# A change to a kernel

A Trainium2 kernel in raw Bass for eight cores. Each change is traced through the code before it is run; then its result is given, and at the end why.

## The inputs

From the reference program:

~~~python
D_MODEL = 1024
BATCH = 4
SEQ = 4096
DEPTH = 1
CHUNK = 64
Q_BLOCK = 128
N_HEADS = 8
HEAD_DIM = 64
V_DIM = 2 * HEAD_DIM
QK_WIDTH = N_HEADS * 2 * HEAD_DIM
ATTN_WIDTH = N_HEADS * V_DIM
CONV_CH = D_MODEL
CONV_WIDTH = 31
D_FF = 4 * D_MODEL
ROPE_THETA = 10000.0
LN_EPS = 1e-5
DEEPNORM_ALPHA = (2.0 * DEPTH) ** 0.25
DEEPNORM_BETA = (8.0 * DEPTH) ** -0.25
SPLIT_SIZES = (QK_WIDTH, QK_WIDTH, ATTN_WIDTH, 2 * CONV_CH, 2 * D_MODEL)
SPLIT_POINTS = tuple(int(v) for v in np.cumsum(SPLIT_SIZES)[:-1])
def setup_inputs(seed: int = 0) -> dict:
    key = jax.random.key(seed)
    ks = jax.random.split(key, 32)
    L, D = DEPTH, D_MODEL
    f32 = jnp.float32
    def nrm(k, shape, scale):
        return jax.random.normal(k, shape, f32) * scale
    x = jax.random.normal(ks[0], (BATCH, SEQ, D), f32)
    offset = jax.random.randint(ks[1], (BATCH, 1), 0, 1024, dtype=jnp.int32)
    positions = (offset + jnp.arange(SEQ, dtype=jnp.int32)[None, :]).astype(jnp.int32)
    s_in = D ** -0.5
    w_q = nrm(ks[2], (L, D, QK_WIDTH), s_in)
    w_k = nrm(ks[3], (L, D, QK_WIDTH), s_in)
    w_v = nrm(ks[4], (L, D, ATTN_WIDTH), s_in * DEEPNORM_BETA)
    w_glu = nrm(ks[5], (L, D, 2 * CONV_CH), s_in)
    w_gate = nrm(ks[6], (L, D, 2 * D), s_in)
    w_in = jnp.concatenate([w_q, w_k, w_v, w_glu, w_gate], axis=-1)
    return {
        "x": x,
        "positions": positions,
        "w_in": w_in,
        "b_glu": nrm(ks[7], (L, 2 * CONV_CH), 0.02),
        "b_gate": nrm(ks[8], (L, 2 * D), 0.02),
        "lambda_q1": nrm(ks[9], (L, HEAD_DIM), 0.1),
        "lambda_k1": nrm(ks[10], (L, HEAD_DIM), 0.1),
        "lambda_q2": nrm(ks[11], (L, HEAD_DIM), 0.1),
        "lambda_k2": nrm(ks[12], (L, HEAD_DIM), 0.1),
        "subln_g": 1.0 + nrm(ks[13], (L, V_DIM), 0.02),
        "dw_kernel": nrm(ks[14], (L, CONV_WIDTH, CONV_CH), CONV_WIDTH ** -0.5),
        "dw_bias": nrm(ks[15], (L, CONV_CH), 0.02),
        "conv_ln_g": 1.0 + nrm(ks[16], (L, CONV_CH), 0.02),
        "conv_ln_b": nrm(ks[17], (L, CONV_CH), 0.02),
        "w_pw2": nrm(ks[18], (L, CONV_CH, D), CONV_CH ** -0.5 * DEEPNORM_BETA),
        "b_pw2": nrm(ks[19], (L, D), 0.02),
        "w_out": nrm(ks[20], (L, D, D), D ** -0.5 * DEEPNORM_BETA),
        "ln1_g": 1.0 + nrm(ks[21], (L, D), 0.02),
        "ln1_b": nrm(ks[22], (L, D), 0.02),
        "w_ff1": nrm(ks[23], (L, D, D_FF), D ** -0.5),
        "w_ff2": nrm(ks[24], (L, D_FF, D), D_FF ** -0.5 * DEEPNORM_BETA),
        "ln2_g": 1.0 + nrm(ks[25], (L, D), 0.02),
        "ln2_b": nrm(ks[26], (L, D), 0.02),
    }
~~~

## The kernel

This version passes the check below. Parts that the changes do not touch are left out, as marked.

~~~python
import math
import numpy as np
from contextlib import ExitStack
import concourse.bass as bass
import concourse.mybir as mybir
from concourse.bass_utils import run_bass_kernel_spmd
F32 = mybir.dt.float32
BF16 = mybir.dt.bfloat16
I32 = mybir.dt.int32
AF = mybir.ActivationFunctionType
ALU = mybir.AluOpType
AX = mybir.AxisListType
D = 1024
KC = 8
SEQ = 4096
NB = 32
NO = 16
H = 8
TOK = 2048
LN_EPS = 1e-5
ALPHA = 2.0 ** 0.25
LAM_INIT = 0.8 - 0.6 * math.exp(0.0)
NPV = 120
NCB = 408
BIG = 2.0 ** 127
NPR = 4480
PI = math.pi
NRB = 4
NA = 4
NT = 3
NG = 4
NP = 5
NW = 5
class Chain:
    def __init__(self, eng, sem):
        self.eng, self.sem, self.n = eng, sem, 0
    def mark(self, ins):
        ins.then_inc(self.sem, 1)
        self.n += 1
    def hold(self):
        self.eng.wait_ge(self.sem, self.n)
class Batch:
    def __init__(self, h, j, slots, first, last, n):
        self.h, self.j, self.slots = h, j, slots
        self.first, self.last = first, last
        self.n = n
        self.buf = n % 2
        self.jj = h * NO + j
def make_batches():
    heads, n = [], 0
    for h in range(H):
        out = []
        for j in range(NO):
            cuts = [list(range(s, min(s + 4, 2 * j + 2))) for s in range(0, 2 * j + 2, 4)]
            for i, slots in enumerate(cuts):
                out.append(Batch(h, j, slots, i == 0, i == len(cuts) - 1, n))
                n += 1
        heads.append(out)
    return heads
class Unit:
    def __init__(self, u, kind, h, i, index):
        self.u, self.kind, self.h, self.i, self.index = u, kind, h, i, index
        self.bank = 6 + u % 2
class Slot:
    def __init__(self, b):
        self.b, self.pieces = b, []
    def done(self, kind):
        return [u for u, half in self.pieces if half and u.kind == kind]
# ... lines 69 to 93 left out
def declare(nc, es):
# ... lines 95 to 117 left out
    k.P8 = es.enter_context(nc.psum_tensor("P8", [128, 8, 512], F32))
    class Region:
        def __init__(self, base):
            self.at = base
        def put(self, name, shape, dtype):
            size = int(np.prod(shape[1:])) * (2 if dtype == BF16 else 4)
            t = nc.alloc_sbuf_tensor_at(name, shape, dtype, offset=self.at)
            self.at += (size + 31) // 32 * 32
            return t
        def several(self, n, name, shape, dtype):
            return [self.put("%s%d" % (name, i), shape, dtype) for i in range(n)]
# ... lines 129 to 217 left out
    r = Region(xn_at)
    k.pr = r.put("pr", [128, 4096], F32)
    k.W = r.several(3, "W", [128, 8, 512], BF16)
    assert r.at <= stage
# ... lines 222 to 225 left out
    r = Region(ra_at)
    k.xo = r.several(2, "xo", [128, D], F32)
    assert r.at <= kq_at
    r = Region(late)
# ... lines 230 to 232 left out
    r = Region(kq_at)
    k.h1 = [r.put("h1_0", [128, 4, D], F32)]
    k.h1b = [r.put("h1b0", [128, D], BF16)]
    assert r.at <= late
    r = Region(pt_end)
    k.h1.append(r.put("h1_1", [128, 4, D], F32))
    k.h1b.append(r.put("h1b1", [128, D], BF16))
    k.h1T = r.put("h1T", [128, KC, 512], BF16)
    k.bst = r.several(2, "bst", [128, 2, 6], F32)
    k.bmv = r.several(2, "bmv", [128, 4], F32)
    k.s = {name: nc.alloc_semaphore(name) for name in (
# ... lines 244 to 251 left out
        "s_gate s_sg s_merge "
        "s_mix s_res1 s_var s_std s_ln1 s_h1b s_ff1 s_relu s_hid s_ff2 s_res2 s_ln2 "
        "s_dve").split()}
    return k
def own_tokens(k, kk, tg):
    return k.xo_bf[:, kk, tg * 512:(tg + 1) * 512]
def phase_tokens(k, kk, hf, t):
    return k.xo_bf[:, kk, hf * 1024:(hf + 1) * 1024].rearrange("p (j q n) -> p q j n", q=8, n=16)[:, 4 * t:4 * t + 4]
def block_tokens(k, kk, tb):
    j = tb // 2
    if tb % 2:
        return k.xo_bf[:, kk, j * 128:(j + 1) * 128]
    return k.xn[j // 4][:, kk, (j % 4) * 128:(j % 4 + 1) * 128]
def step(u):
    return u // 4 % 2, 4 * (u // 8) + u % 4
def group_cut(k, e):
    return k.cq[e // 4 % 2][:, 4 * (e % 4):4 * (e % 4) + 4, :]
def by_block(half, tl):
    return half.rearrange("p (q j n) -> p j q n", q=8, n=16)[:, 4 * tl:4 * tl + 4]
def in_blocks(cols):
    return cols.rearrange("p (j q n) -> p j q n", q=8, n=16)
def raw_cut(k, n):
    tg, c = n // KC, n % KC
    return by_block(k.cm[:, c, tg // 2 * 1024:(tg // 2 + 1) * 1024], tg % 2)
def key_block(sl):
    return 3 * (sl // 2) + 2 * (sl % 2)
def program_sp(k):
# ... lines 279 to 284 left out
    def spread(u):
        hf, c = step(u)
        sp.wait_ge(s["s_us"], u + 1)
        rows = k.ud[hf, c * 128:(c + 1) * 128, :]
        sp.dma_start(out=rows, in_=k.ust[u % 2][:, :, :, :].rearrange("p q j n -> p (q j n)")
                     ).then_inc(s["d_ud%d" % (u % 2)], 16)
        sp.wait_ge(s["d_ud%d" % (u % 2)], 16 * (u // 2 + 1))
        if u >= 3:
            sp.wait_ge(s["s_conv"], 2 * (u - 2))
        sp.dma_start(out=k.U2[u % 3][:, :, :], in_=rows.rearrange("(g c) (q f) -> (c q) g f", c=16, q=8)
                     ).then_inc(s["d_u2%d" % (u % 3)], 16)
    def gather(m):
        hf, c = step(2 * m)
        rows = k.zd[hf, c * 128:(c + 2) * 128, :]
        sp.wait_ge(s["s_y"], 4 * (m + 1))
        sp.dma_start(out=rows.rearrange("(g c) (p f) -> (c p) g f", c=16, p=8), in_=k.cq[m % 2][:, :, :]
                     ).then_inc(s["d_zd"], 16)
        sp.wait_ge(s["d_zd"], 16 * (m + 1))
        if hf:
            sp.wait_ge(s["s_wm"], c + 2)
        sp.dma_start(out=k.cm[:, c:c + 2, hf * 1024:(hf + 1) * 1024],
                     in_=rows.rearrange("(c p) f -> p c f", p=128)).then_inc(s["d_cr"], 16)
# ... lines 307 to 312 left out
    def turn_kq(g):
        h = g // 4
        sp.wait_ge(s["s_qk"], 8 * (g + 1))
        if g == 4:
            sp.wait_ge(s["s_pw2"], 32)
        if h >= 2:
            sp.wait_ge(s["s_score"], k.batches_to[h - 1])
        sp.dma_start_transpose(out=k.KQ[h % 2][:, 12 * (g % 4):12 * (g % 4) + 12, :],
                               in_=k.kq[g % 2][:, :, :].rearrange("p a d -> p (a d)")).then_inc(s["d_kq%d" % (g % 2)], 16)
    def turn_att(h, lo, hi):
        sp.wait_ge(s["s_att16"], NO * h + hi)
        if h:
            sp.wait_ge(s["s_merge"], 4 * h)
        sp.dma_start_transpose(out=k.attT[:, lo * 128:hi * 128].rearrange("p (j t) -> p j t", t=128),
                               in_=k.att16[h % 2][:, lo:hi, :].rearrange("p j d -> p (j d)")
                               ).then_inc(s["d_att" if h < H - 1 else "d_at%d" % (lo // 4)], 16)
    def load_w(q):
        b = q % NW
        if q >= NW:
            tg, r = (q - NW) // 16, (q - NW) % 16
            if r < 8:
                sp.wait_ge(s["s_ff1"], 32 * tg + 4 * (r + 1))
            else:
                sp.wait_ge(s["s_ff2"], 8 * tg + r - 7)
        sp.dma_start(out=k.W[b][:, :, :].rearrange("p a n -> p (a n)"), in_=k.wfb[q % 16]).then_inc(s["d_w%d" % b], 16)
    def turn_h1(tb):
        sp.wait_ge(s["s_h1b"], tb + 1)
        if tb % 4 == 0 and tb:
            sp.wait_ge(s["s_ff1"], 8 * tb)
        sp.dma_start_transpose(out=k.h1T[:, :, (tb % 4) * 128:(tb % 4 + 1) * 128],
                               in_=k.h1b[tb % 2][:, :]).then_inc(s["d_h1T%d" % (tb % 2)], 16)
    for h in range(H):
        if h >= 2:
# ... lines 346 to 349 left out
    sp.wait_ge(s["s_rope"], NB * H)
    sp.dma_start(out=k.pr[:, :], in_=k.prow[0:1, 128:4224].broadcast_to([128, 4096])).then_inc(s["d_pr"], 16)
    sp.wait_ge(s["d_pre"], 256)
    for q in range(3):
        load_w(q)
    for tg in range(4):
# ... lines 356 to 359 left out
    for tb in range(4):
        turn_h1(tb)
    for tg in range(4):
# ... lines 363 to 367 left out
    for tbl in range(4):
        sp.wait_ge(s["d_y%d" % tbl], 64)
def load_wgl(k, u):
    if u >= NG:
        k.nc.gpsimd.wait_ge(k.s["s_glu"], 3 * (u + 1))
    k.nc.gpsimd.dma_start(out=k.wgl[u % NG][:, :, :].rearrange("p k n -> p (k n)"), in_=k.w_glu[u]
                          ).then_inc(k.s["d_wgl%d" % (u % NG)], 16)
def load_xt(k, tg):
    k.nc.gpsimd.dma_start(
        out=k.xo_bf[:, :, tg * 512:(tg + 1) * 512],
        in_=k.xoT[:, tg * 512:(tg + 1) * 512].rearrange("(k p) n -> p k n", p=128),
    ).then_inc(k.s["d_xt%d" % tg], 16)
def load_xh(k, hf):
    k.nc.gpsimd.dma_start(
        out=k.xh_bf[:, :, :], in_=k.xhT[:, hf * 256:(hf + 1) * 256].rearrange("(k p) n -> p k n", p=128),
    ).then_inc(k.s["d_xh"], 16)
def load_wqkv(k, h):
    hb = h % 2
    k.nc.gpsimd.dma_start(out=k.wqkv[hb][:, :, :].rearrange("p k n -> p (k n)"), in_=k.w_qkv[h]).then_inc(k.s["d_wqkv%d" % hb], 16)
def load_wg(k, h):
    k.nc.gpsimd.dma_start(out=k.wg[:, :, :].rearrange("p k n -> p (k n)"), in_=k.w_gate[h]).then_inc(k.s["d_wg"], 16)
def program_pool(k, units, slots):
# ... lines 390 to 407 left out
    def squares(e):
        cut = group_cut(k, e)
        po.wait_ge(s["s_y"], e + 1)
        if e >= 2:
            po.wait_ge(s["s_stat"], e - 1)
        po.tensor_tensor(out=k.ysq[e % 2][:, :, :], in0=cut, in1=cut, op=ALU.mult).then_inc(s["s_ysq"], 1)
    def center(n):
        tg, c = n // KC, n % KC
        po.wait_ge(s["d_cr"], 16 * (8 if tg // 2 else 6))
        po.wait_ge(s["s_bc"], 2 * (tg // 2) + 1)
        if n >= NT:
            po.wait_ge(s["s_z"], n - NT + 1)
        po.tensor_tensor(out=in_blocks(k.t1[n % NT][:, :]), in0=raw_cut(k, n), in1=by_block(k.bmean[:, :], tg % 2),
                         op=ALU.subtract).then_inc(s["s_t0"], 1)
# ... lines 422 to 462 left out
    def rope(u):
        p, tb, g = u.index, u.i, u.index // 8
        cs = slice(0, 4) if tb % 2 else slice(2, 4)
        RA = k.ra[p % NRB][:, :].rearrange("p (c t d) -> p c t d", c=4, t=2)
        RB = k.rb[p % NRB][:, :].rearrange("p (c t d) -> p c t d", c=4, t=2)
        lo = 3 * (tb % 8 // 2) + tb % 2
        hi = lo + 1 + tb % 2
        QK = k.kq[g % 2][:, lo:hi, :].rearrange("p a (c t d) -> p (a c) t d", c=2, t=2)
# ... lines 471 to 473 left out
        po.tensor_tensor(out=QK[:, :, 0, :], in0=RA[:, cs, 0, :], in1=RB[:, cs, 1, :], op=ALU.subtract)
        po.tensor_tensor(out=QK[:, :, 1, :], in0=RB[:, cs, 0, :], in1=RA[:, cs, 1, :], op=ALU.add).then_inc(s["s_qk"], 1)
    def root(b):
        rs = k.rs[b.jj % NA]
        po.wait_ge(s["s_nrm"], b.jj + 1)
        mark(po.tensor_scalar(out=rs[:, 1:2], in0=rs[:, 0:1], scalar1=1.0 / 128.0, scalar2=LN_EPS, op0=ALU.mult, op1=ALU.add))
        po.tensor_tensor(out=rs[:, 2:3], in0=rs[:, 1:2], in1=cst[:, 3:4], op=ALU.pow).then_inc(s["s_rs"], 1)
    own = Chain(po, s["s_pool"])
    def mark(ins):
        own.mark(ins)
        own.hold()
# ... lines 485 to 524 left out
    def load_xo(tb):
        if tb >= 2:
            po.wait_ge(s["s_res1"], 2 * (tb - 1))
        po.dma_start(out=k.xo[tb % 2][:, :], in_=k.xown[tb * 128:(tb + 1) * 128, :]).then_inc(s["d_xo%d" % (tb % 2)], 16)
    def store(tb):
        po.wait_ge(s["s_ln2"], tb + 1)
        po.dma_start(out=k.y[tb * 128:(tb + 1) * 128, :], in_=k.h1[tb // 4 % 2][:, tb % 4, :]).then_inc(s["d_y%d" % (tb % 4)], 16)
    po.wait_ge(s["s_qk"], NB * H)
    for tb in range(6):
        load_xo(tb)
    for tg in range(4):
        for tb in range(4 * tg + 6, min(4 * tg + 10, 16)):
            load_xo(tb)
        for tb in range(4 * tg, 4 * tg + 4):
            store(tb)
def program_pe(k, units, slots):
    pe, s, P8 = k.nc.tensor, k.s, k.P8
    def glu(u):
        hf, c = step(u)
        pe.wait_ge(s["d_wgl%d" % (c % NG)], 16 * (c // NG + 1))
        for t in range(3):
# ... lines 546 to 554 left out
            for part in range(2):
                for kk in range(KC):
                    rhs = k.xh_bf[:, kk, :] if t == 2 else phase_tokens(k, kk, hf, t)
                    bank = P8[:, 2 * part + g % 2, 0:n]
                    if t < 2:
                        bank = bank.rearrange("p (q j n) -> p q j n", q=4, n=16)
                    mm = pe.matmul(bank, k.wgl[c % NG][:, kk, part * 128:(part + 1) * 128], rhs,
                                   start=(kk == 0), stop=(kk == KC - 1))
            mm.then_inc(s["s_glu"], 1)
    def conv(u):
        hf, c = step(u)
        pe.wait_ge(s["s_wm"], c + 1)
        pe.wait_ge(s["d_u2%d" % (u % 3)], 16 * (u // 3 + 1))
        for b in range(2):
            if u >= 1:
                pe.wait_ge(s["s_y"], 2 * u - 1 + b)
            for gi in range(4):
                rows = k.U2[u % 3][:, 4 * b + gi, :].rearrange("p (j n) -> p j n", n=20)
                out = P8[:, 4 + b, gi * 128:(gi + 1) * 128].rearrange("p (j n) -> p j n", n=16)
                for m in range(5):
                    mm = pe.matmul(out, k.Wm[c % 4][:, 4 * b + gi, m, :], rows[:, :, 4 - m:20 - m], start=(m == 0),
                                   stop=(m == 4))
            mm.then_inc(s["s_conv"], 1)
    def stats(u):
        cols = slice(128 * step(u)[0], 128 * step(u)[0] + 128)
        for e in (2 * u, 2 * u + 1):
            cut = group_cut(k, e)
            pe.wait_ge(s["s_y"], e + 1)
            for gi in range(4):
                pe.matmul(P8[:, 6, cols], k.oneb[:, :], cut[:, gi, :], start=(e == 0 and gi == 0), stop=False,
                          skip_group_check=True)
            pe.wait_ge(s["s_ysq"], e + 1)
            for gi in range(4):
                mm = pe.matmul(P8[:, 7, cols], k.oneb[:, :], k.ysq[e % 2][:, gi, :], start=(e == 0 and gi == 0),
                               stop=False, skip_group_check=True)
            mm.then_inc(s["s_stat"], 1)
    def spread(hf):
        if hf == 0:
            pe.wait_ge(s["s_u"], 48)
        for i in range(2):
# ... lines 595 to 597 left out
            for q in range(8):
                for part in range(3):
                    mm = pe.matmul(P8[:, 2 * i + q // 4, q % 4 * 128:q % 4 * 128 + 128],
                                   k.first[:, q:q + 1].to_broadcast([128, 128]), k.parts[i][:, part, :],
                                   start=(q % 4 == 0 and part == 0), stop=False, skip_group_check=True)
            mm.then_inc(s["s_spread"], 1)
    def pw2(o):
        tg, dc = o // KC, o % KC
# ... lines 606 to 612 left out
        for c in range(KC):
            mm = pe.matmul(P8[:, o % 4, :], k.wpw[:, c, dc * 128:(dc + 1) * 128], k.zT[tg % 2][:, c, :],
                           start=(c == 0), stop=(c == KC - 1))
        mm.then_inc(s["s_pw2"], 1)
    for u in range(2 * KC):
        glu(u)
        if u >= 2:
            conv(u - 2)
        if u >= 3:
            stats(u - 3)
    conv(14)
    stats(13)
    conv(15)
    stats(14)
    spread(0)
    stats(15)
    pe.wait_ge(s["s_norm"], 2)
    def unit(u, half):
        if half == 0:
            if u.kind == "proj" and u.i == 0:
                pe.wait_ge(s["d_wqkv%d" % (u.h % 2)], 16 * (u.h // 2 + 1))
            if u.kind == "gate" and u.i == 0:
                pe.wait_ge(s["d_wg"], 16 * (u.h + 1))
            if u.u >= 2:
                before = units[u.u - 2]
                pe.wait_ge(s["s_rope" if before.kind == "proj" else "s_sg"], before.index + 1)
        for kk in range(4 * half, 4 * half + 4):
            if u.kind == "proj":
                c0 = 0 if u.i % 2 else 128
                mm = pe.matmul(P8[:, u.bank, c0:384], block_tokens(k, kk, u.i), k.wqkv[u.h % 2][:, kk, c0:384],
                               start=(kk == 0), stop=(kk == KC - 1))
            else:
                part = u.i % 2
                mm = pe.matmul(P8[:, u.bank, :], k.wg[:, kk, part * 128:(part + 1) * 128], own_tokens(k, kk, u.i // 2),
                               start=(kk == 0), stop=(kk == KC - 1))
        if half:
            mm.then_inc(s["s_proj" if u.kind == "proj" else "s_gate"], 1)
    turned = 0
    def scores(b):
        nonlocal turned
        g = 4 * b.h + (2 * b.j + 1) // 8
        while turned <= g:
            pe.wait_ge(s["d_kq%d" % (turned % 2)], 16 * (turned // 2 + 1))
            turned += 1
        if b.n >= 2:
            pe.wait_ge(s["s_exp"], b.n - 1)
        else:
            pe.wait_ge(s["s_cm2"], 32)
        KQ = k.KQ[b.h % 2]
        for c in range(2):
            for i, sl in enumerate(b.slots):
                mm = pe.matmul(P8[:, 2 * b.buf + c, i * 128:(i + 1) * 128], KQ[64 * c:64 * c + 64, key_block(sl), :],
                               KQ[64 * c:64 * c + 64, 3 * b.j + 1, :], start=True, stop=True)
        mm.then_inc(s["s_score"], 1)
    def values(b):
        pt = k.PT[b.n % NP]
        if b.last:
            pe.wait_ge(s["s_msk"], b.jj + 1)
        else:
            pe.wait_ge(s["s_exp"], b.n + 1)
        if b.first and b.jj >= 2:
            pe.wait_ge(s["s_nrm"], b.jj - 1)
        if b.first and b.j == 0:
            pe.wait_ge(s["s_rope"], NB * (b.h + 1))
            if b.h < 2:
                pe.wait_ge(s["s_ones"], b.h + 1)
        for c in range(2):
            for i, sl in enumerate(b.slots):
                mm = pe.matmul(P8[:, 4 + b.jj % 2, c * 129:(c + 1) * 129], pt[:, c, i * 128:(i + 1) * 128],
                               k.VX[b.h % 2][:, sl, 0:129], start=(b.first and c == 0 and i == 0), stop=False,
                               skip_group_check=True)
        mm.then_inc(s["s_pv"], 1)
    def mix(tg):
        if tg == 0:
            pe.wait_ge(s["d_wout"], 16)
            pe.wait_ge(s["s_merge"], 4 * (H - 1) + 1)
            pe.wait_ge(s["s_sg"], 8 * H)
        else:
            pe.wait_ge(s["s_merge"], 4 * H)
            if tg >= 2:
                pe.wait_ge(s["s_res2"], 8 * (tg - 1))
        for i in range(8):
            tb, hf = 4 * tg + i // 2, i % 2
            if i >= 4:
                pe.wait_ge(s["s_res1"], 8 * tg + i - 3)
            if tg == 0 and i == 2:
                pe.wait_ge(s["s_nrm"], H * NO)
            for c in range(KC):
                mm = pe.matmul(P8[:, 4 + (i + 2) % 4, :], k.cm[:, c, tb * 128:(tb + 1) * 128],
                               k.Wout[:, c, hf * 512:(hf + 1) * 512], start=(c == 0), stop=(c == KC - 1))
            mm.then_inc(s["s_mix"], 1)
    for u in units[:NB]:
        if u.i == 8:
            spread(1)
        if u.i % 8 == 0:
            pe.wait_ge(s["d_xn%d" % (u.i // 8)], 16)
        unit(u, 0)
        unit(u, 1)
    for o in range(32):
        pw2(o)
    scores(slots[0].b)
    scores(slots[1].b)
    for n in range(0, len(slots), 2):
        if n + 2 < len(slots):
            scores(slots[n + 2].b)
            scores(slots[n + 3].b)
        for u, half in slots[n].pieces + slots[n + 1].pieces:
            unit(u, half)
        values(slots[n].b)
        values(slots[n + 1].b)
    mix(0)
    def ff1(tg):
        pe.wait_ge(s["d_h1T0"], 32 * (tg + 1))
        pe.wait_ge(s["d_h1T1"], 32 * (tg + 1))
        if tg == 0:
            pe.wait_ge(s["s_exp"], k.batches_to[H])
        for f in range(32):
            n, q = tg * 32 + f, tg * 16 + f // 4
            if f % 4 == 0:
                pe.wait_ge(s["d_w%d" % (q % NW)], 16 * (q // NW + 1))
            if f >= 4:
                pe.wait_ge(s["s_relu"], n - 3)
            elif f == 0 and tg:
                pe.wait_ge(s["s_res2"], 8 * tg - 4)
            for c in range(KC):
                mm = pe.matmul(P8[:, f % 4, :], k.W[q % NW][:, c, (f % 4) * 128:(f % 4 + 1) * 128], k.h1T[:, c, :],
                               start=(c == 0), stop=(c == KC - 1))
            mm.then_inc(s["s_ff1"], 1)
    def ff2(tg, hf):
        if hf == 0:
            pe.wait_ge(s["s_relu"], 32 * (tg + 1))
        elif tg < 3:
            pe.wait_ge(s["s_res1"], 8 * (tg + 2))
        else:
            pe.wait_ge(s["s_res2"], 8 * tg)
        if tg == 3 and hf == 1:
            for g8 in range(4):
                q = 16 * tg + 12 + g8
                pe.wait_ge(s["d_w%d" % (q % NW)], 16 * (q // NW + 1))
            for tbl in range(4):
                for g8 in range(4):
                    for fl in range(8):
                        mm = pe.matmul(P8[:, 4 * hf + tbl, :], k.hidT[:, 8 * g8 + fl, tbl * 128:(tbl + 1) * 128],
                                       k.W[(16 * tg + 12 + g8) % NW][:, fl, :], start=(g8 == 0 and fl == 0),
                                       stop=(g8 == 3 and fl == 7))
                mm.then_inc(s["s_ff2"], 1)
            return
        for g8 in range(4):
            q = tg * 16 + 8 + hf * 4 + g8
            pe.wait_ge(s["d_w%d" % (q % NW)], 16 * (q // NW + 1))
            pe.wait_ge(s["s_hid"], 32 * tg + 8 * g8 + 8)
            for tbl in range(4):
                for fl in range(8):
                    mm = pe.matmul(P8[:, 4 * hf + tbl, :], k.hidT[:, 8 * g8 + fl, tbl * 128:(tbl + 1) * 128], k.W[q % NW][:, fl, :],
                                   start=(g8 == 0 and fl == 0), stop=(g8 == 3 and fl == 7))
            mm.then_inc(s["s_ff2"], 1)
    for tg in range(4):
        ff1(tg)
        if tg < 3:
            mix(tg + 1)
        ff2(tg, 0)
        ff2(tg, 1)
def program_act(k, units, slots):
    ac, s, P8, cst, pv = k.nc.scalar, k.s, k.P8, k.cst, k.pv
    def gate(u):
        c = step(u)[1]
        for t in range(3):
            g = 3 * u + t
            n = 256 if t == 2 else 512
            ac.wait_ge(s["s_glu"], g + 1)
            if g >= 2:
                ac.wait_ge(s["s_u"], g - 1)
            ac.activation(out=k.sgb[g % 2][:, 0:n], in_=P8[:, 2 + g % 2, 0:n], func=AF.Sigmoid, bias=pv[:, 8 + c:9 + c],
                          scale=1.0).then_inc(s["s_sig"], 1)
    def tables():
        ac.wait_ge(s["s_cst"], 1)
        for i, dst in enumerate((k.sinT, k.cosT)):
            ac.wait_ge(s["s_ang"], i + 1)
            ac.activation(out=dst[:, :, :], in_=k.ang2[:, :, :], func=AF.Sin, bias=cst[:, 0:1],
                          scale=1.0).then_inc(s["s_trig"], 1)
        ac.wait_ge(s["s_lam"], 1)
        ac.activation(out=k.lamc[:, 2:4], in_=k.lamc[:, 0:2], func=AF.Exp, bias=cst[:, 0:1],
                      scale=1.0).then_inc(s["s_lexp"], 1)
    def root(hf):
        ac.wait_ge(s["s_norm"], hf + 1)
        ac.activation(out=k.msq[:, :], in_=k.msq[:, :], func=AF.Sqrt, bias=cst[:, 2:3], scale=1.0).then_inc(s["s_sqrt"], 1)
    def spread(hf):
        for i, dst in enumerate((k.bmean, k.brstd)):
            ac.wait_ge(s["s_spread"], 2 * hf + i + 1)
            if hf:
                ac.wait_ge(s["s_t1" if i else "s_t0"], 16)
            ac.copy(out=dst[:, :].rearrange("p (b n) -> p b n", b=2), in_=P8[:, 2 * i:2 * i + 2, :]).then_inc(s["s_bc"], 1)
    def silu(n):
        tg, c = n // KC, n % KC
        if tg >= 2:
            ac.wait_ge(s["s_pw2"], 8 * (tg - 1))
        ac.wait_ge(s["s_t1"], n + 1)
        ac.activation(out=k.zT[tg % 2][:, c, :], in_=k.t1[n % NT][:, :], func=AF.Silu,
                      bias=pv[:, 112 + c:113 + c], scale=pv[:, 104 + c:105 + c]).then_inc(s["s_z"], 1)
    def pointwise(o):
        tg, dc = o // KC, o % KC
        ac.wait_ge(s["s_pw2"], o + 1)
        ac.activation(out=k.cm[:, dc, tg * 512:(tg + 1) * 512], in_=P8[:, o % 4, :], func=AF.Identity,
                      bias=k.pvh[:, 16 + dc:17 + dc], scale=0.5).then_inc(s["s_cm2"], 1)
    ac.wait_ge(s["d_init"], 80)
    tables()
    for u in range(2 * KC):
        gate(u)
        if u == 14:
            root(0)
    spread(0)
    root(1)
    for n in range(16):
        silu(n)
    spread(1)
    for o in range(8):
        pointwise(o)
    for n in range(16, 32):
        silu(n)
        pointwise(n - 8)
    for o in range(24, 32):
        pointwise(o)
    def exponential(b):
        n = len(b.slots) * 128
        ac.wait_ge(s["s_score"], b.n + 1)
        if b.n >= NP:
            ac.wait_ge(s["s_pv"], b.n - NP + 1)
        ac.activation(out=k.PT[b.n % NP][:, :, 0:n], in_=P8[:, 2 * b.buf:2 * b.buf + 2, 0:n], func=AF.Exp, bias=cst[:, 0:1],
                      scale=0.125).then_inc(s["s_exp"], 1)
    def sigmoid(u):
        part, c = u.i % 2, 8 * (u.i % 2) + u.h
        if u.h < H - 1:
            dst = k.sC if part else k.sA
            if u.index >= 2:
                ac.wait_ge(s["s_merge"], u.index // 2)
        else:
            dst = k.sl[u.i]
            if u.i == 0:
                ac.wait_ge(s["s_proj"], NB * H)
                ac.wait_ge(s["d_kq0"], 16 * 2 * H)
                ac.wait_ge(s["d_kq1"], 16 * 2 * H)
        ac.wait_ge(s["s_gate"], u.index + 1)
        ac.activation(out=dst[:, :], in_=P8[:, u.bank, :], func=AF.Tanh, bias=k.pvh[:, c:c + 1],
                      scale=0.5).then_inc(s["s_sg"], 1)
    for n in range(0, len(slots), 2):
        exponential(slots[n].b)
        exponential(slots[n + 1].b)
        if n >= 2:
            for u in slots[n - 2].done("gate") + slots[n - 1].done("gate"):
                sigmoid(u)
    for u in slots[-2].done("gate") + slots[-1].done("gate"):
        sigmoid(u)
    def std(n):
        ac.wait_ge(s["s_var"], n + 1)
        ac.activation(out=k.bmv[n % 2][:, 2:3], in_=k.bmv[n % 2][:, 1:2], func=AF.Sqrt, bias=cst[:, 2:3],
                      scale=1.0).then_inc(s["s_std"], 1)
    def ln1(tg):
        for r in range(5):
            tb = 4 * tg + r
            if r < 4:
                std(ln_place(1, tb))
            if r >= 1:
                ac.wait_ge(s["s_ln1"], tb)
                if tb - 1 >= 2:
                    ac.wait_ge(s["d_h1T%d" % ((tb - 1) % 2)], 16 * ((tb - 1) // 2))
                ac.copy(out=k.h1b[(tb - 1) % 2][:, :], in_=k.h1[tg % 2][:, r - 1, :]).then_inc(s["s_h1b"], 1)
    def relu(tg, f):
        n = 32 * tg + f
        ac.wait_ge(s["s_ff1"], n + 1)
        if n >= 4:
            ac.wait_ge(s["s_hid"], n - 3)
        ac.activation(out=k.hr[f % 4][:, :], in_=P8[:, f % 4, :], func=AF.Relu, bias=cst[:, 0:1],
                      scale=1.0).then_inc(s["s_relu"], 1)
    ln1(0)
    for tg in range(4):
        for f in range(32):
            relu(tg, f)
            if tg >= 1 and f % 6 == 2 and f // 6 < 4:
                std(ln_place(2, 4 * (tg - 1) + f // 6))
        if tg < 3:
            ln1(tg + 1)
    for r in range(4):
        std(ln_place(2, 12 + r))
def program_dve(k, units, slots):
    ve, s, P8, pv = k.nc.vector, k.s, k.P8, k.pv
    own = Chain(ve, s["s_dve"])
    def tables():
        ve.wait_ge(s["s_cst"], 1)
        own.mark(ve.tensor_copy(out=k.posf[:, :], in_=k.posi[:, :]))
        c1 = 6.28125
        c2 = 2 * PI - c1
        own.hold()
        own.mark(ve.tensor_tensor(out=k.ang[:, :, :], in0=k.posf[:, :].unsqueeze(2).broadcast_to([128, NB, 32]),
                                  in1=k.invf[:, :].unsqueeze(1).to_broadcast([128, NB, 32]), op=ALU.mult))
        for i in range(2):
            if i == 1:
                own.mark(ve.tensor_scalar(out=k.ang[:, :, :], in0=k.ang[:, :, :], scalar1=0.5 * PI, scalar2=None, op0=ALU.add))
            own.hold()
            own.mark(ve.tensor_scalar(out=k.angi[:, :, :], in0=k.ang[:, :, :], scalar1=1.0 / (2 * PI), scalar2=None,
                                      op0=ALU.mult))
            own.hold()
            own.mark(ve.tensor_copy(out=k.angn[:, :, :], in_=k.angi[:, :, :]))
            own.hold()
            if i == 1:
                ve.wait_ge(s["s_trig"], 1)
            own.mark(ve.scalar_tensor_tensor(out=k.ang2[:, :, :], in0=k.angn[:, :, :], scalar=-c1, in1=k.ang[:, :, :],
                                             op0=ALU.mult, op1=ALU.add))
            own.hold()
            own.mark(ve.scalar_tensor_tensor(out=k.ang2[:, :, :], in0=k.angn[:, :, :], scalar=-c2, in1=k.ang2[:, :, :],
                                             op0=ALU.mult, op1=ALU.add))
            own.hold()
            ve.tensor_scalar(out=k.ang2[:, :, :], in0=k.ang2[:, :, :], scalar1=-3.141592, scalar2=3.141592,
                             op0=ALU.max, op1=ALU.min).then_inc(s["s_ang"], 1)
        ve.tensor_tensor(out=k.lq[:, 0:64], in0=k.pr0[:, 128:192], in1=k.pr0[:, 192:256], op=ALU.mult)
        own.mark(ve.tensor_tensor(out=k.lq[:, 64:128], in0=k.pr0[:, 256:320], in1=k.pr0[:, 320:384], op=ALU.mult))
        own.hold()
        ve.reduce_sum(out=k.lamc[:, 0:1], in_=k.lq[:, 0:64], axis=AX.X)
        ve.reduce_sum(out=k.lamc[:, 1:2], in_=k.lq[:, 64:128], axis=AX.X).then_inc(s["s_lam"], 1)
        ve.tensor_scalar(out=k.sg04[:, :], in0=k.pr0[:, 0:128], scalar1=0.5 * (1.0 - LAM_INIT), scalar2=None, op0=ALU.mult)
        ve.tensor_scalar(out=k.pvh[:, :], in0=pv[:, 16:40], scalar1=0.5, scalar2=None, op0=ALU.mult)
        ve.wait_ge(s["s_lexp"], 1)
        own.mark(ve.tensor_tensor(out=k.lamc[:, 4:5], in0=k.lamc[:, 2:3], in1=k.lamc[:, 3:4], op=ALU.subtract))
        own.hold()
        ve.tensor_scalar(out=k.lamc[:, 5:6], in0=k.lamc[:, 4:5], scalar1=-1.0, scalar2=-LAM_INIT, op0=ALU.mult,
                         op1=ALU.add).then_inc(s["s_consts"], 1)
    def taps(c):
        if c >= 4:
            ve.wait_ge(s["s_conv"], 2 * (c + 1))
        for b in range(2):
            mm = ve.tensor_tensor(
                out=k.Wm[c % 4][:, 4 * b:4 * b + 4, :, :].rearrange("p g m (c q) -> p (g m) c q", q=8),
                in0=k.dwl[c][:, b * 160:(b + 1) * 160].rearrange("p (a q) -> p a q", q=8).unsqueeze(2).to_broadcast([128, 20, 16, 8]),
                in1=k.mask16[:, :].unsqueeze(1).unsqueeze(3).to_broadcast([128, 20, 16, 8]), op=ALU.mult)
        mm.then_inc(s["s_wm"], 1)
    def glu(u):
        hf, c = step(u)
        rows = k.ust[u % 2][:, :, :, :].rearrange("p q j n -> p (q j) n")
        if u >= 2:
            ve.wait_ge(s["d_ud%d" % (u % 2)], 16 * (u // 2))
        for t in range(3):
            g = 3 * u + t
            n = 256 if t == 2 else 512
            out = rows[:, :, 0:4] if t == 2 else rows[:, 32 * t:32 * t + 32, 4:20]
            w = 4 if t == 2 else 16
            ve.wait_ge(s["s_sig"], g + 1)
            ve.scalar_tensor_tensor(out=out, in0=P8[:, g % 2, 0:n].rearrange("p (r n) -> p r n", n=w),
                                    scalar=pv[:, c:c + 1],
                                    in1=k.sgb[g % 2][:, 0:n].rearrange("p (r n) -> p r n", n=w),
                                    op0=ALU.add, op1=ALU.mult).then_inc(s["s_u"], 1)
        ve.wait_ge(s["s_u"], 3 * u + 3)
        first = k.ust[u % 2][:, :, 0, 0:4]
        ve.tensor_scalar(out=first, in0=first, scalar1=1.0 if hf else k.hv[:, 0:1], scalar2=None,
                         op0=ALU.mult).then_inc(s["s_us"], 1)
    def bias(e):
        c, b, m = step(e // 2)[1], e % 2, e // 4
        ve.wait_ge(s["s_conv"], e + 1)
        if e % 4 == 0 and m >= 2:
            ve.wait_ge(s["d_zd"], 16 * (m - 1))
            ve.wait_ge(s["s_stat"], 4 * (m - 1))
        ve.tensor_tensor(out=group_cut(k, e), in0=P8[:, 4 + b, :].rearrange("p (g t) -> p g t", t=128),
                         in1=pv[:, 40 + 8 * c + 4 * b:44 + 8 * c + 4 * b].unsqueeze(2).broadcast_to([128, 4, 128]),
                         op=ALU.add).then_inc(s["s_y"], 1)
    def norm(hf):
        cols = slice(128 * hf, 128 * hf + 128)
        ve.wait_ge(s["s_stat"], 32 if hf else 24)
        if hf:
            ve.wait_ge(s["s_spread"], 2)
        own.mark(ve.tensor_copy(out=k.mean[:, :], in_=P8[:, 6, cols]))
        own.hold()
        own.mark(ve.tensor_tensor(out=k.msq[:, :], in0=P8[:, 6, cols], in1=k.mean[:, :], op=ALU.mult))
        own.hold()
        ve.tensor_tensor(out=k.msq[:, :], in0=P8[:, 7, cols], in1=k.msq[:, :], op=ALU.subtract).then_inc(s["s_norm"], 1)
    def split(i, table):
        out = k.parts[i]
        own.mark(ve.tensor_copy(out=out[:, 0, :], in_=table[:, :]))
        for part in range(1, 3):
            own.hold()
            own.mark(ve.tensor_tensor(out=table[:, :], in0=table[:, :], in1=out[:, part - 1, :], op=ALU.subtract))
            own.hold()
            last = ve.tensor_copy(out=out[:, part, :], in_=table[:, :])
            if part == 1:
                own.mark(last)
        last.then_inc(s["s_parts"], 1)
    def deviation(hf):
        ve.wait_ge(s["s_sqrt"], hf + 1)
        own.mark(ve.reciprocal(out=k.rstd[:, :], in_=k.msq[:, :]))
        own.hold()
        split(1, k.rstd)
    def scale(n):
        tg = n // KC
        ve.wait_ge(s["s_t0"], n + 1)
        if n % 16 == 0:
            ve.wait_ge(s["s_bc"], 2 * (tg // 2) + 2)
        t1 = in_blocks(k.t1[n % NT][:, :])
        ve.tensor_tensor(out=t1, in0=t1, in1=by_block(k.brstd[:, :], tg % 2), op=ALU.mult).then_inc(s["s_t1"], 1)
    ve.wait_ge(s["d_init"], 80)
    tables()
# ... lines 1010 to 1035 left out
    def rope(u):
        p, h, tb = u.index, u.h, u.i
        c0 = 0 if tb % 2 else 128
        nco = 4 if tb % 2 else 2
        cs = slice(4 - nco, 4)
        pps = P8[:, u.bank, :]
        T = pps[:, c0:256].rearrange("p (c t d) -> p c t d", c=nco, t=2)
        cosb = k.cosT[:, tb, :].unsqueeze(1).unsqueeze(1).to_broadcast([128, nco, 2, 32])
        sinb = k.sinT[:, tb, :].unsqueeze(1).unsqueeze(1).to_broadcast([128, nco, 2, 32])
        RA = k.ra[p % NRB][:, :].rearrange("p (c t d) -> p c t d", c=4, t=2)
        RB = k.rb[p % NRB][:, :].rearrange("p (c t d) -> p c t d", c=4, t=2)
# ... lines 1047 to 1051 left out
        ve.tensor_copy(out=k.VX[h % 2][:, tb, 0:128], in_=pps[:, 256:384])
        if p >= NRB:
            ve.wait_ge(s["s_qk"], p - NRB + 1)
        ve.tensor_tensor(out=RA[:, cs], in0=T, in1=cosb, op=ALU.mult)
        ve.tensor_tensor(out=RB[:, cs], in0=T, in1=sinb, op=ALU.mult).then_inc(s["s_rope"], 1)
    def mask(b):
        n = len(b.slots) * 128
        pt = k.PT[b.n % NP][:, :, n - 256:n]
        ve.wait_ge(s["s_exp"], b.n + 1)
        ve.tensor_tensor(out=pt, in0=pt, in1=k.cmask[:, :].unsqueeze(1).to_broadcast([128, 2, 256]),
                         op=ALU.min).then_inc(s["s_msk"], 1)
    def difference(b):
        bank, st, d, A, rs = P8[:, 4 + b.jj % 2, :], k.nst[b.jj % 2], k.dd[b.jj % 2], k.Aj[b.jj % NA], k.rs[b.jj % NA]
        ve.wait_ge(s["s_pv"], b.n + 1)
        own.mark(ve.reciprocal(out=st[:, 0:2], in_=bank[:, 0:258].rearrange("p (c v) -> p c v", c=2)[:, :, 128]))
        own.hold()
        own.mark(ve.tensor_tensor(out=st[:, 2:3], in0=st[:, 1:2], in1=k.lamc[:, 5:6], op=ALU.mult))
        own.mark(ve.tensor_scalar(out=d[:, :], in0=bank[:, 0:128], scalar1=st[:, 0:1], scalar2=None, op0=ALU.mult))
        own.hold()
        own.mark(ve.scalar_tensor_tensor(out=A[:, :], in0=bank[:, 129:257], scalar=st[:, 2:3], in1=d[:, :],
                                         op0=ALU.mult, op1=ALU.add))
        own.hold()
        ve.scalar_tensor_tensor(out=k.junk[:, :], in0=A[:, :], scalar=1.0, in1=A[:, :], op0=ALU.mult, op1=ALU.mult,
                                accum_out=rs[:, 0:1]).then_inc(s["s_nrm"], 1)
    def normed(b):
        if b.j == 0 and b.h >= 2:
            ve.wait_ge(s["d_att"], 16 * (b.h - 1))
        ve.wait_ge(s["s_rs"], b.jj + 1)
        ve.scalar_tensor_tensor(out=k.att16[b.h % 2][:, b.j, :], in0=k.Aj[b.jj % NA][:, :], scalar=k.rs[b.jj % NA][:, 2:3],
                                in1=k.sg04[:, :], op0=ALU.mult, op1=ALU.mult).then_inc(s["s_att16"], 1)
    def merge(h, tg):
        sl = slice(tg * 512, (tg + 1) * 512)
        A, C = (k.sA, k.sC) if h < H - 1 else (k.sl[2 * tg], k.sl[2 * tg + 1])
        if h < H - 1:
            ve.wait_ge(s["d_att"], 16 * (h + 1))
        else:
            ve.wait_ge(s["d_at%d" % tg], 16)
        ve.wait_ge(s["s_sg"], 8 * h + 2 * tg + 2)
        ve.scalar_tensor_tensor(out=A[:, :], in0=A[:, :], scalar=1.0, in1=k.attT[:, sl], op0=ALU.add, op1=ALU.mult)
        own.mark(ve.scalar_tensor_tensor(out=C[:, :], in0=C[:, :], scalar=1.0, in1=k.cm[:, h, sl], op0=ALU.add, op1=ALU.mult))
        own.hold()
        ve.tensor_tensor(out=k.cm[:, h, sl], in0=A[:, :], in1=C[:, :], op=ALU.add).then_inc(s["s_merge"], 1)
    for i in range(16):
        scale(i)
        rope(units[2 * i])
        rope(units[2 * i + 1])
    for n in range(16, 32):
        scale(n)
    diff, norm, ready = None, [], []
    for n, slot in enumerate(slots):
        b = slot.b
        if b.last:
            mask(b)
        for u in slot.done("proj"):
            rope(u)
        if diff is not None:
            difference(diff)
            norm.append((n + 2, diff))
        diff = b if b.last else None
        while norm and norm[0][0] <= n:
            normed(norm.pop(0)[1])
        while ready and ready[0][0] <= n:
            merge(*ready.pop(0)[1])
        ready += [(n + 2, (u.h, u.i // 2)) for u in slot.done("gate") if u.i % 2]
    difference(diff)
    for _, b in norm:
        normed(b)
    normed(diff)
    for _, unit in ready:
        merge(*unit)
    ve.wait_ge(s["d_pr"], 16)
    def stats(n, row):
        st, mv = k.bst[n % 2], k.bmv[n % 2]
        ve.bn_stats(out=st[:, 0, :], in_=row[:, 0:512])
        own.mark(ve.bn_stats(out=st[:, 1, :], in_=row[:, 512:1024]))
        own.hold()
        ve.bn_aggr(out=mv[:, 0:2], in_=st[:, :, :].rearrange("p a b -> p (a b)")).then_inc(s["s_var"], 1)
    def normalize(n, row, g, b, done):
        mv = k.bmv[n % 2]
        ve.wait_ge(s["s_std"], n + 1)
        own.mark(ve.reciprocal(out=mv[:, 3:4], in_=mv[:, 2:3]))
        own.mark(ve.scalar_tensor_tensor(out=row, in0=row, scalar=mv[:, 0:1], in1=g, op0=ALU.subtract, op1=ALU.mult))
        own.hold()
        ve.scalar_tensor_tensor(out=row, in0=row, scalar=mv[:, 3:4], in1=b, op0=ALU.mult, op1=ALU.add).then_inc(done, 1)
    def ln1(tg):
        for r in range(5):
            if r < 4:
                tb = 4 * tg + r
                ve.wait_ge(s["d_xo%d" % (tb % 2)], 16 * (tb // 2 + 1))
                if tg >= 2:
                    ve.wait_ge(s["d_y%d" % r], 16 * (tg - 1))
                for hf in range(2):
                    hs = slice(hf * 512, (hf + 1) * 512)
                    ve.wait_ge(s["s_mix"], 2 * tb + hf + 1)
                    mm = ve.scalar_tensor_tensor(out=k.h1[tg % 2][:, r, hs], in0=k.xo[tb % 2][:, hs], scalar=ALPHA,
                                                 in1=P8[:, 4 + (2 * r + hf + 2) % 4, :], op0=ALU.mult, op1=ALU.add)
                    mm.then_inc(s["s_res1"], 1)
                ve.wait_ge(s["s_res1"], 2 * tb + 2)
                stats(ln_place(1, tb), k.h1[tg % 2][:, r, :])
            if r >= 1:
                normalize(ln_place(1, 4 * tg + r - 1), k.h1[tg % 2][:, r - 1, :], k.pr[:, 0:1024], k.pr[:, 1024:2048],
                          s["s_ln1"])
    def res2(tg, hf, r):
        hs = slice(hf * 512, (hf + 1) * 512)
        if tg == 3 and hf == 1:
            ve.wait_ge(s["s_ff2"], 8 * tg + 4 + r + 1)
        elif r == 0:
            ve.wait_ge(s["s_ff2"], 8 * tg + 4 * hf + 4)
        ve.scalar_tensor_tensor(out=k.h1[tg % 2][:, r, hs], in0=k.h1[tg % 2][:, r, hs], scalar=ALPHA, in1=P8[:, 4 * hf + r, :],
                                op0=ALU.mult, op1=ALU.add).then_inc(s["s_res2"], 1)
    def stats2(tg, r):
        ve.wait_ge(s["s_res2"], 8 * tg + 4 + r + 1)
        stats(ln_place(2, 4 * tg + r), k.h1[tg % 2][:, r, :])
    def normalize2(tg, r):
        normalize(ln_place(2, 4 * tg + r), k.h1[tg % 2][:, r, :], k.pr[:, 2048:3072], k.pr[:, 3072:4096], s["s_ln2"])
    def hidden(tg, f):
        hr = k.hr[f % 4][:, :]
        ve.wait_ge(s["s_relu"], tg * 32 + f + 1)
        ve.tensor_tensor(out=k.hidT[:, f, :], in0=hr, in1=hr, op=ALU.mult).then_inc(s["s_hid"], 1)
    ln1(0)
    for tg in range(4):
        for f in range(32):
            hidden(tg, f)
            if tg >= 1 and f % 3 == 2 and f // 3 < 9:
                i = f // 3
                if i % 2 == 0 and i < 8:
                    stats2(tg - 1, i // 2)
                if i % 2 == 1:
                    normalize2(tg - 1, i // 2)
        if tg < 3:
            ln1(tg + 1)
        for r in range(4):
            res2(tg, 0, r)
        if tg < 3:
            for r in range(4):
                res2(tg, 1, r)
    for r in range(4):
        res2(3, 1, r)
        stats2(3, r)
        normalize2(3, r)
def ln_place(which, tb):
    tg, r = tb // 4, tb % 4
    if which == 1:
        return r if tg == 0 else 4 + 8 * (tg - 1) + r
    return 8 + 8 * tg + r if tg < 3 else 28 + r
def build_program():
    nc = bass.Bass("TRN2", target_bir_lowering=False)
    es = ExitStack()
    k = declare(nc, es)
    heads = make_batches()
    units, slots = make_slots(heads)
    k.batches_to = [sum(len(bs) for bs in heads[:h]) for h in range(H + 1)]
    program_sp(k)
    program_pool(k, units, slots)
    program_pe(k, units, slots)
    program_act(k, units, slots)
    program_dve(k, units, slots)
    return nc
def token_order():
    return np.arange(128).reshape(16, 8).T.reshape(-1)
def core_out(out, core):
    b, half = core // 2, core % 2
    idx = np.concatenate([(2 * j + half) * 128 + token_order() for j in range(NO)])
    return out[b][idx]
def make_in_maps(inp):
    x = np.asarray(inp["x"], dtype=np.float32)
    positions = np.asarray(inp["positions"]).astype(np.int32)
    f = lambda k: np.ascontiguousarray(np.asarray(inp[k], dtype=np.float32)[0])
    w_in, w_pw2, w_out = f("w_in"), f("w_pw2"), f("w_out")
    def tiles(*bases):
        parts = [w_in[:, b:b + 1024].reshape(KC, 128, 8, 128) for b in bases]
        return np.ascontiguousarray(np.stack(parts, axis=3).transpose(2, 1, 0, 3, 4).reshape(8, 128, KC * 128 * len(bases)))
    w_qkv, w_glu, w_gate = tiles(0, 1024, 2048), tiles(3072, 4096), tiles(5120, 6144)
    w_ff = np.concatenate([
        f("w_ff1").reshape(8, 128, 8, 512).transpose(2, 1, 0, 3).reshape(8, 128, 4096),
        f("w_ff2").reshape(4, 8, 128, 2, 512).transpose(3, 0, 2, 1, 4).reshape(8, 128, 4096)])
    col = lambda v, n: np.asarray(v, dtype=np.float32).reshape(n, 128).T
    grp = lambda v: np.repeat(np.asarray(v, dtype=np.float32).reshape(64, 16).T, 8, axis=0)
    pvec = np.concatenate([
        col(inp["b_glu"][0], 16), col(inp["b_gate"][0], 16), col(inp["b_pw2"][0], 8),
        grp(inp["dw_bias"][0]), col(inp["conv_ln_g"][0], 8), col(inp["conv_ln_b"][0], 8)], axis=1).astype(np.float32)
    assert pvec.shape == (128, NPV)
    dwk = np.asarray(inp["dw_kernel"], dtype=np.float32)[0]
    dwl = np.zeros((8, 16, 64, 5, 8), dtype=np.float32)
    for q in range(8):
        for m in range(5):
            for p in range(8):
                lag = 8 * m + p - q
                if 0 <= lag < 31:
                    dwl[q, :, :, m, p] = dwk[30 - lag].reshape(64, 16).T
    dwl = np.ascontiguousarray(dwl.transpose(1, 0, 2, 3, 4).reshape(128, 8, 320))
    prow = np.concatenate([
        np.asarray(inp[k], dtype=np.float32).reshape(-1) for k in
        ["subln_g", "ln1_g", "ln1_b", "ln2_g", "ln2_b", "lambda_q1", "lambda_k1", "lambda_q2", "lambda_k2"]
    ]).reshape(1, NPR).astype(np.float32)
    order = token_order()
    late = order >= 64
    maps = []
    for core in range(8):
# ... lines 1251 to 1269 left out
        cblk[:, 16:144] = np.tile(np.eye(8) / 1024.0, (16, 16))
# ... lines 1271 to 1277 left out
def kernel(**inputs):
    maps = make_in_maps(inputs)
    nc = build_program()
    res = run_bass_kernel_spmd(nc, maps, core_ids=list(range(8)))
    out = np.zeros((4, SEQ, D), dtype=np.float32)
    for core in range(8):
        b, half = core // 2, core % 2
        yc = np.asarray(res.results[core]["y"], dtype=np.float32)
        for j in range(NO):
            g = 2 * j + half
            out[b, g * 128 + token_order()] = yc[j * 128:(j + 1) * 128]
    return out
~~~

## The check

Each version is built for the chip and then run in the instruction-level simulator with its race detector on. The run must end, and the outputs must be finite and agree with the reference within bounds. A version can fail by a data race, a semaphore race, a deadlock, NaN or inf, wrong values, a read of memory that it has not written, or a refusal by the build. The simulator fills memory that was never written with NaN and refuses most reads of bytes that still belong to an earlier tile. The race detector takes semaphore waits and drains, with what follows from them, as order. Queue order serves between TensorE's matmuls and transposes, except in the row-tile case below; on another engine it does not order a compute instruction's write after an earlier compute instruction's read, whatever the distance. It also counts as data races, when nothing orders them, two engines on one PSUM bank and 32-partition quadrant, reads included; two matmuls from different row tiles of one tiling mode into one bank and quadrant; and two Pool instructions in which different Q7 cores both read or both write the same 16 partitions, the cores being counted from each operand's start partition. A wait on an engine's compute instruction covers its earlier compute instructions. Most reads of SBUF or PSUM bytes last written under another tensor's name are refused, padding included.

## Change 1, to the kernel above

~~~diff
--- before.py
+++ after.py
@@ -766,9 +766,10 @@
                     mm = pe.matmul(P8[:, 4 * hf + tbl, :], k.hidT[:, 8 * g8 + fl, tbl * 128:(tbl + 1) * 128], k.W[q % NW][:, fl, :],
                                    start=(g8 == 0 and fl == 0), stop=(g8 == 3 and fl == 7))
             mm.then_inc(s["s_ff2"], 1)
+    mix(1)
     for tg in range(4):
         ff1(tg)
-        if tg < 3:
+        if 0 < tg < 3:
             mix(tg + 1)
         ff2(tg, 0)
         ff2(tg, 1)
@@ -866,16 +867,18 @@
         ac.wait_ge(s["s_var"], n + 1)
         ac.activation(out=k.bmv[n % 2][:, 2:3], in_=k.bmv[n % 2][:, 1:2], func=AF.Sqrt, bias=cst[:, 2:3],
                       scale=1.0).then_inc(s["s_std"], 1)
+    def cast(tb):
+        ac.wait_ge(s["s_ln1"], tb + 1)
+        if tb >= 2:
+            ac.wait_ge(s["d_h1T%d" % (tb % 2)], 16 * (tb // 2))
+        ac.copy(out=k.h1b[tb % 2][:, :], in_=k.h1[tb // 4 % 2][:, tb % 4, :]).then_inc(s["s_h1b"], 1)
     def ln1(tg):
         for r in range(5):
             tb = 4 * tg + r
             if r < 4:
                 std(ln_place(1, tb))
             if r >= 1:
-                ac.wait_ge(s["s_ln1"], tb)
-                if tb - 1 >= 2:
-                    ac.wait_ge(s["d_h1T%d" % ((tb - 1) % 2)], 16 * ((tb - 1) // 2))
-                ac.copy(out=k.h1b[(tb - 1) % 2][:, :], in_=k.h1[tg % 2][:, r - 1, :]).then_inc(s["s_h1b"], 1)
+                cast(tb - 1)
     def relu(tg, f):
         n = 32 * tg + f
         ac.wait_ge(s["s_ff1"], n + 1)
@@ -887,9 +890,12 @@
     for tg in range(4):
         for f in range(32):
             relu(tg, f)
-            if tg >= 1 and f % 6 == 2 and f // 6 < 4:
-                std(ln_place(2, 4 * (tg - 1) + f // 6))
-        if tg < 3:
+            if f % 6 == 2 and f // 6 < 4:
+                std(ln_place(2, 4 * (tg - 1) + f // 6) if tg else ln_place(1, 4 + f // 6))
+        if tg == 0:
+            for tb in range(4, 8):
+                cast(tb)
+        elif tg < 3:
             ln1(tg + 1)
     for r in range(4):
         std(ln_place(2, 12 + r))
@@ -1133,24 +1139,29 @@
         own.mark(ve.scalar_tensor_tensor(out=row, in0=row, scalar=mv[:, 0:1], in1=g, op0=ALU.subtract, op1=ALU.mult))
         own.hold()
         ve.scalar_tensor_tensor(out=row, in0=row, scalar=mv[:, 3:4], in1=b, op0=ALU.mult, op1=ALU.add).then_inc(done, 1)
+    def res1(tb):
+        tg, r = tb // 4, tb % 4
+        ve.wait_ge(s["d_xo%d" % (tb % 2)], 16 * (tb // 2 + 1))
+        if tg >= 2:
+            ve.wait_ge(s["d_y%d" % r], 16 * (tg - 1))
+        for hf in range(2):
+            hs = slice(hf * 512, (hf + 1) * 512)
+            ve.wait_ge(s["s_mix"], 2 * tb + hf + 1)
+            mm = ve.scalar_tensor_tensor(out=k.h1[tg % 2][:, r, hs], in0=k.xo[tb % 2][:, hs], scalar=ALPHA,
+                                         in1=P8[:, 4 + (2 * r + hf + 2) % 4, :], op0=ALU.mult, op1=ALU.add)
+            mm.then_inc(s["s_res1"], 1)
+    def stats1(tb):
+        ve.wait_ge(s["s_res1"], 2 * tb + 2)
+        stats(ln_place(1, tb), k.h1[tb // 4 % 2][:, tb % 4, :])
+    def normalize1(tb):
+        normalize(ln_place(1, tb), k.h1[tb // 4 % 2][:, tb % 4, :], k.pr[:, 0:1024], k.pr[:, 1024:2048], s["s_ln1"])
     def ln1(tg):
         for r in range(5):
             if r < 4:
-                tb = 4 * tg + r
-                ve.wait_ge(s["d_xo%d" % (tb % 2)], 16 * (tb // 2 + 1))
-                if tg >= 2:
-                    ve.wait_ge(s["d_y%d" % r], 16 * (tg - 1))
-                for hf in range(2):
-                    hs = slice(hf * 512, (hf + 1) * 512)
-                    ve.wait_ge(s["s_mix"], 2 * tb + hf + 1)
-                    mm = ve.scalar_tensor_tensor(out=k.h1[tg % 2][:, r, hs], in0=k.xo[tb % 2][:, hs], scalar=ALPHA,
-                                                 in1=P8[:, 4 + (2 * r + hf + 2) % 4, :], op0=ALU.mult, op1=ALU.add)
-                    mm.then_inc(s["s_res1"], 1)
-                ve.wait_ge(s["s_res1"], 2 * tb + 2)
-                stats(ln_place(1, tb), k.h1[tg % 2][:, r, :])
+                res1(4 * tg + r)
+                stats1(4 * tg + r)
             if r >= 1:
-                normalize(ln_place(1, 4 * tg + r - 1), k.h1[tg % 2][:, r - 1, :], k.pr[:, 0:1024], k.pr[:, 1024:2048],
-                          s["s_ln1"])
+                normalize1(4 * tg + r - 1)
     def res2(tg, hf, r):
         hs = slice(hf * 512, (hf + 1) * 512)
         if tg == 3 and hf == 1:
@@ -1169,16 +1180,23 @@
         ve.wait_ge(s["s_relu"], tg * 32 + f + 1)
         ve.tensor_tensor(out=k.hidT[:, f, :], in0=hr, in1=hr, op=ALU.mult).then_inc(s["s_hid"], 1)
     ln1(0)
+    for tb in range(4, 8):
+        res1(tb)
     for tg in range(4):
         for f in range(32):
             hidden(tg, f)
-            if tg >= 1 and f % 3 == 2 and f // 3 < 9:
+            if f % 3 == 2 and f // 3 < 8:
                 i = f // 3
-                if i % 2 == 0 and i < 8:
-                    stats2(tg - 1, i // 2)
-                if i % 2 == 1:
+                if i % 2 == 0:
+                    if tg:
+                        stats2(tg - 1, i // 2)
+                    else:
+                        stats1(4 + i // 2)
+                elif tg:
                     normalize2(tg - 1, i // 2)
-        if tg < 3:
+                else:
+                    normalize1(4 + i // 2)
+        if 0 < tg < 3:
             ln1(tg + 1)
         for r in range(4):
             res2(tg, 0, r)
~~~

### Trace

1. The diff, hunk by hunk.
- PE: `mix(1)` is issued once before the `tg` loop, ahead of `ff1(0)`. The in-loop call is narrowed to `0 < tg < 3`. It touches P8 banks 4 to 7, `cm`, `Wout`, `s_mix`, `s_res1`, `s_merge`.
- ACT: `cast(tb)` is factored out of `ln1`. It touches `h1b`, `s_ln1`, `d_h1T0/1`, `s_h1b`.
- ACT: the relu loop now runs `std` at tg 0 too, for places 4 to 7. Four casts follow that loop, and `ln1(1)` is gone.
- DVE: `res1`, `stats1` and `normalize1` are split out of `ln1`.
- DVE: `res1(4..7)` runs after `ln1(0)`. `stats1`/`normalize1` of blocks 4 to 7 are interleaved with `hidden(0, f)`, and `ln1(1)` is dropped.

2. PE banks in `mix`. The output is `P8[:, 4 + (i + 2) % 4, :]`, so i = 0..7 gives banks 6, 7, 4, 5, 6, 7, 4, 5. The reader is `in1=P8[:, 4 + (2 * r + hf + 2) % 4, :]`. For tb 0 it reads banks 6, 7; tb 1 reads 4, 5; tb 2 reads 6, 7; tb 3 reads 4, 5. Numbering the `s_res1` increments from 1, reads 5, 6, 7, 8 take what `mix(0)` i = 4, 5, 6, 7 wrote.

3. Waits inside `mix`. `if i >= 4: pe.wait_ge(s["s_res1"], 8 * tg + i - 3)`. In `mix(0)`, i = 4 waits for 1, i = 5 for 2, i = 6 for 3, i = 7 for 4. Thus when `mix(0)` has been issued whole, PE knows only that reads 1 to 4 are done. In `mix(1)`, i = 4 waits for 9 and i = 7 for 12, but i = 0..3 have no `s_res1` wait.

4. Question: what orders `mix(1)` i = 0, which writes bank 6 with `start=(c == 0)`, after read 5 (tb 2, hf 0) of bank 6? At tg 1 the entry waits are `pe.wait_ge(s["s_merge"], 4 * H)` and nothing more, since `if tg >= 2` is false. `s_merge` reaches 32 on DVE at `for _, unit in ready: merge(*unit)`, which stands before `ln1(0)`. So that wait says nothing of any `res1` read.

5. What ordered it before? `ff1(0)` lay between `mix(0)` and `mix(1)`, and begins `pe.wait_ge(s["d_h1T0"], 32 * (tg + 1))` and the same on `d_h1T1`. Reaching 32 on both needs four transposes, which need `s_h1b` 4, hence `s_ln1` 4, hence all eight `res1` reads. The moved call now stands in front of those waits. The order that they supplied is gone from i = 0..3.

6. The schedule by hand. After `mix(0)` i = 7 (needs `s_res1` 4, that is, block 1 done), PE issues eight matmuls into bank 5, then passes the merge wait and writes bank 6. DVE after read 4 still runs `stats` for tb 1, then `normalize` of tb 0, which waits on `s_std`, and only then reaches read 5. Eight 512-column matmuls take about 1.7 us warm by the Trainium skill's 216 ns gap in the TensorE page. DVE has two `bn_stats`, an aggregate, and two 1024-wide passes first, so PE may well overwrite bank 6 before it is read. In any case no wait orders the PE write against the DVE read. The same holds for i = 1 (bank 7, read 6), i = 2 (bank 4, read 7), i = 3 (bank 5, read 8). The Trainium skill's PSUM page says that TensorE writing a bank and quadrant that VectorE reads at once raises a collision, so this is also a bank conflict.

7. Could `s_mix` or another count close it? The DVE waits `s_mix >= 2 * tb + hf + 1` hold the reader until its value is written, not the next writer. `s_mix` going on to 9 would only make a late reader pass. Nothing on PE between `mix(0)` and `mix(1)` waits. The finding stands: a read-then-overwrite without order.

8. Deadlock around the moved calls. `mix(1)` i = 4 needs `s_res1` 9, from `res1(4)` hf 0, which needs `s_mix` 9 (i = 0, issued without a wait) and `ln1(0)` complete. `ln1(0)` needs ACT `std` 0..3 only, not PE. `d_xo0` for tb 4 needs `load_xo(4)`, which waits `s_res1` 6. For tb 7, `load_xo(7)` waits 12, given by `res1(5)`. No cycle.

9. Statistics places. `ln_place(1, 4..7)` gives 4 to 7. DVE runs `stats1(4)` at f = 2, `normalize1(4)` at f = 5, and so on to `normalize1(7)` at f = 23. ACT runs `std` at f = 2, 8, 14, 20. `std(4)` follows relu 2 and needs `s_var` 5, after `hidden(2)`, which needs relu count 3, already issued. `normalize1(4)` at f = 5 needs `s_std` 5. Relu 6 waits `s_hid` 3, reached before. Then `ln_place(2, 0)` is 8, in sequence. This closes.

10. Changing `f // 3 < 9` to `< 8`: at i = 8 the old code did neither branch, so the limit drops nothing.

11. Casts. `cast(4)` waits `s_ln1` 5 and `d_h1T0` 32; `cast(5)` waits `d_h1T1` 32; `cast(6)` waits `d_h1T0` 48, which needs `turn_h1(4)` with `s_ff1` 32. PE's `ff1(0)` is complete by then without help from the casts. Closed.

12. Later banks. `ff2(0, 0)` uses banks 0 to 3 after `s_relu` 32. `ff2(0, 1)` uses banks 4 to 7 after `s_res1` 16, which covers `res1(7)`. `mix(2)` waits `s_res2` 8. These close. `h1_1` is written earlier, but what else lies at `pt_end` is left out, so no claim is made there.

13. Weighing. The one certain fault is `mix(1)` i = 0..3 overwriting banks 6, 7, 4, 5 with no wait for `s_res1` 5 to 8. It is present on every schedule for a race detector. Wrong values could also follow, but the race detector meets the unordered pair. The forecast is a data race on PSUM.

Verdict before the run: it fails with a data race (chance of passing: 3 in 100).

### Result

The version failed with a data race.

~~~text
PsumBankConflict: PSUM bank conflict (core 0): DVE READ(P8) and the earlier PE WRITE(P8) both use PSUM bank 6, partitions 0-31, and nothing orders them: the earlier instruction is PE instruction #13352 and engine DVE is only synchronized with PE instructions through #13320.
Prior Instruction I-17547 :  PE Matmult out=[dt.float32@P8_set+3072:[[4096, 128], [1, 512]]] in=[dt.bfloat16@Wout_153_set+7168:[[8192, 128], [1, 512]], dt.bfloat16@cm_43_set+14848:[[16384, 128], [1, 128]]] start_tensor_calc=False stop_tensor_calc=True tile_size=(128, 128) tile_position=(0, 0)  update:S[s_mix]++1
Current Instruction I-26301 : DVE TensorScalarPtr out=[dt.float32@h1_0_162_set+2048:[[4096, 128], [1, 512]]] in=[dt.float32@xo0_154_set:[[1024, 128], [1, 512]], 1.189207115002721, dt.float32@P8_set+3072:[[4096, 128], [1, 512]]] op0=AluOpType.mult reverse0=False op1=AluOpType.add reverse1=False apply_transpose=False is_tensor_scalar_addr=False is_scalar_tensor_tensor=True is_tensor_tensor_scan=False negate_second_output=False  update:S[s_res1]++1
~~~

## Trying a fix

Steps 4 and 6 found this. PE #13352 is the bank 6 matmul of `mix(1)` i = 0, and the DVE read of `h1_0` row 2 with `xo0` is read 5; DVE is synchronized with PE only through #13320. The repair must order i = 0..3 after reads 5 to 8: `8 * tg + i - 3` already gives them.

~~~diff
--- before.py
+++ after.py
@@ -694,5 +694,5 @@
         for i in range(8):
             tb, hf = 4 * tg + i // 2, i % 2
-            if i >= 4:
+            if i >= 4 or tg == 1:
                 pe.wait_ge(s["s_res1"], 8 * tg + i - 3)
             if tg == 0 and i == 2:
~~~

`mix(1)` i = 0..3 now waits for `s_res1` 5 to 8, the reads of banks 6, 7, 4 and 5. Those reads need `s_mix` 5 to 8, already issued, plus `xo` loads and `std` that need no later PE work, so no cycle appears. The remaining risk is the earlier write of `h1_1` over left-out tensors at `pt_end`. The waits on `s_mix` 9, `s_std` 4 and the merges likely cover their last uses, so a pass is expected. Chance of passing: 90 in 100.

The patched version passed the check.

The run confirms that no race or deadlock is left for this check; the patched version was not run on a chip. It cures the fault: each refill waits for the read of its own bank, so the early `mix(1)` stays. One entry wait for `s_res1` 8 at tg 1 would also serve, but orders more. The instruction of read 5 reads `xo0` and bank 6 and writes row 2 of `h1_0`; it does not read that row. The forecast's word on tensors at `pt_end` was a guess at left-out lines; the pass shows no conflict there.

## Why change 1 failed

A matmul that refills a PSUM bank must be ordered after the last read of the bank's old contents; a wait that holds the reader for its data does not give that order. Before the change, `ff1(0)` stood between `mix(0)` and `mix(1)`, and its waits on `d_h1T0` and `d_h1T1` implied all eight reads. On a chip the Trainium skill's PSUM page makes the overlap `PSUM_COLLISION`, and an early overwrite would give wrong sums (not run).

The trace in hindsight. Steps 3 to 6 decided it, and their counts hold. Step 8 has false words. Its "`ln1(0)` needs ACT `std` 0..3 only, not PE" is wrong: its `res1` part also waits for `s_mix` 1 to 8, which PE gives in `mix(0)`, and for the loads counted on `d_xo0` and `d_xo1`. Its "issued without a wait" for i = 0 passes over the entry wait for `s_merge` 32 that step 4 names. The finding of no cycle stands, since `mix(0)` comes before `mix(1)` on PE and, of `s_res1`, waits only for 1 to 4, the merges stand before `ln1(0)` on DVE, and the patched version ran to its end. Step 6's timing was a guess, not needed. Step 12 left `pt_end` open; the patched version, which keeps that early `h1_1` write, settles it for this check.

To carry over. When a call that refills rotating PSUM banks is moved ahead of another call, list the waits that the skipped call made, and check that each bank's first refill waits for the last read of its old contents.
